# A change to a kernel

A Trainium2 kernel in Tile for eight cores. Each change is traced through the code before it is run; then its result is given, and at the end why.

## The inputs

From the reference program:

~~~python
D_MODEL = 2048
BATCH = 1
SEQ = 256
DEPTH = 1
CHUNK = 64
Q_BLOCK = 128
D_CONV = D_MODEL // 2
D_ATTN = D_MODEL - D_CONV
N_HEADS = 8
HEAD_DIM = D_ATTN // N_HEADS // 2
V_DIM = 2 * HEAD_DIM
CONV_WIDTH = 31
N_GROUPS = 4
EXPERTS_PER_GROUP = 8
N_EXPERTS = N_GROUPS * EXPERTS_PER_GROUP
TOP_K = 2
D_EXPERT = 512
D_Q = N_HEADS * 2 * HEAD_DIM
D_V = N_HEADS * V_DIM
D_IN = 2 * D_CONV + 2 * D_Q + D_V
EPS = 1e-6
kernel_name = "hymba_conformer_diffattn_hiermoe_block"
_drawn_inputs = setup_float32
def setup_float32(seed: int = 0) -> dict:
    key = jax.random.key(0)
    ks = jax.random.split(key, 24)
    nrm = lambda k, shape, s: jax.random.normal(k, shape, jnp.float32) * s
    L = DEPTH
    return {
        "x": nrm(ks[0], (BATCH, SEQ, D_MODEL), 1.0),
        "norm1_g": 1.0 + nrm(ks[1], (L, D_MODEL), 0.02),
        "w_in": nrm(ks[2], (L, D_MODEL, D_IN), D_MODEL ** -0.5),
        "conv_dw_kernel": nrm(ks[3], (L, CONV_WIDTH, D_CONV), CONV_WIDTH ** -0.5),
        "conv_dw_bias": nrm(ks[4], (L, D_CONV), 0.02),
        "conv_ln_g": 1.0 + nrm(ks[5], (L, D_CONV), 0.02),
        "conv_ln_b": nrm(ks[6], (L, D_CONV), 0.02),
        "q_norm_g": 1.0 + nrm(ks[7], (L, 2, HEAD_DIM), 0.02),
        "k_norm_g": 1.0 + nrm(ks[8], (L, 2, HEAD_DIM), 0.02),
        "lambda_q1": nrm(ks[9], (L, HEAD_DIM), 0.1),
        "lambda_k1": nrm(ks[10], (L, HEAD_DIM), 0.1),
        "lambda_q2": nrm(ks[11], (L, HEAD_DIM), 0.1),
        "lambda_k2": nrm(ks[12], (L, HEAD_DIM), 0.1),
        "subln_g": 1.0 + nrm(ks[13], (L, V_DIM), 0.02),
        "w_out": nrm(ks[14], (L, D_CONV + D_V, D_MODEL), (D_CONV + D_V) ** -0.5),
        "norm2_g": 1.0 + nrm(ks[15], (L, D_MODEL), 0.02),
        "w_group": nrm(ks[16], (L, D_MODEL, N_GROUPS), D_MODEL ** -0.5),
        "b_group": nrm(ks[17], (L, N_GROUPS), 0.01),
        "w_router": nrm(ks[18], (L, N_GROUPS, D_MODEL, EXPERTS_PER_GROUP), D_MODEL ** -0.5),
        "b_router": nrm(ks[19], (L, N_GROUPS, EXPERTS_PER_GROUP), 0.01),
        "w_gate": nrm(ks[20], (L, N_EXPERTS, D_MODEL, D_EXPERT), D_MODEL ** -0.5),
        "w_up": nrm(ks[21], (L, N_EXPERTS, D_MODEL, D_EXPERT), D_MODEL ** -0.5),
        "w_down": nrm(ks[22], (L, N_EXPERTS, D_EXPERT, D_MODEL), D_EXPERT ** -0.5),
    }
def setup_float32(seed=0):
    import zlib
    import numpy as np
    out = dict(_drawn_inputs(seed))
    spreads = {}
    factors = {'conv_ln_g': 7.878,
     'lambda_q1': 2.862,
     'lambda_k1': 4.396,
     'b_group': 26.112,
     'b_router': 15.378,
     'conv_ln_b': 6.842,
     'q_norm_g': 5.19,
     'k_norm_g': 4.46,
     'lambda_k2': 3.823,
     'subln_g': 7.346,
     'norm2_g': 3.041}
    for name, (base, spread) in spreads.items():
        noise = np.random.default_rng([zlib.crc32(name.encode()), seed]).standard_normal(out[name].shape)
        drawn = base * np.exp(spread * noise) if base else spread * noise
        out[name] = __import__('jax').numpy.asarray(drawn.astype(out[name].dtype))
    for name, factor in factors.items():
        out[name] = (out[name] * factor).astype(out[name].dtype)
    return out
def setup_inputs():
    return {k: jnp.asarray(v).astype(jnp.bfloat16) for k, v in setup_float32(0).items()}
~~~

## The kernel

This version passes the check below.

~~~python
import concourse.bass as bass
from concourse import mybir
from concourse.libnrt import PhysicalAddress
from concourse.replica_groups import get_dma_mask_from_physical, logical_to_physical_core_id
ALL = ("core_a", "core_b", "hbm")
BF = mybir.dt.bfloat16
F16 = mybir.dt.float16
F32 = mybir.dt.float32
OP = mybir.AluOpType
AF = mybir.ActivationFunctionType
AX = mybir.AxisListType
EPS = 1e-6
LAM0 = 0.2
BIG = 1e30
GROUPS = [list(range(8))]
C = 64
NL = 50
NR = 20
DEPTH = 4
def input_shard_spec():
    return {
        "conv_dw_kernel": (None, None, ALL),
        "conv_dw_bias": (None, ALL),
        "conv_ln_g": (None, ALL),
        "conv_ln_b": (None, ALL),
        "w_out": (None, None, ALL),
        "norm2_g": (None, ALL),
        "w_group": (None, ALL, None),
        "w_router": (None, None, ALL, None),
        "w_gate": (None, ALL, None, None),
        "w_up": (None, ALL, None, None),
        "w_down": (None, None, None, ALL),
    }
def kernel(tc, ins, outs):
    nc = tc.nc
    V, S, G, T = nc.vector, nc.scalar, nc.gpsimd, nc.tensor
    out = outs[0]
    def allgather(every, mine, pattern="R p f -> S p R f"):
        with tc.collective(replica_groups=GROUPS, shared_outs=[every], sems=1) as cc:
            (recv,) = cc.sems
            inc = cc.remote_dma_broadcast_einops(every, mine, remote_sem=recv, repeat=pattern)
            cc.wait_inc(recv, inc, acquire=[every])
    with (
        tc.sbuf_pool(name="wts", bufs=1) as wpool,
        tc.sbuf_pool(name="keep", bufs=1) as keep,
        tc.psum_pool(name="psA", bufs=2) as ps_tp,
        tc.psum_pool(name="psB", bufs=4) as ps_mm,
        tc.psum_pool(name="psC", bufs=1) as ps_acc,
    ):
        def bank(name, dt=F32, n=512):
            return ps_mm.tile([128, n], dt, name=name, tag="mm")
        def tbank(name, dt=F32, n=512):
            return ps_tp.tile([128, n], dt, name=name, tag="tp")
        identf = keep.tile([128, 128], F32, name="identf")
        identh = keep.tile([128, 128], F16, name="identh")
        identb = keep.tile([128, 128], BF, name="identb")
        onesf = keep.tile([128, 128], F32, name="onesf")
        mhalf = keep.tile([128, 8], F32, name="mhalf")
        tri = keep.tile([128, 128], F16, name="tri")
        onesh = keep.tile([128, 128], F16, name="onesh")
        iota_s = keep.tile([128, C], F16, name="iota_s")
        iota_p = keep.tile([128, 1], F32, name="iota_p")
        xs = keep.tile([128, 2, 256], BF, name="xs")
        h = keep.tile([128, 2, 256], F32, name="h")
        g2 = keep.tile([128, 256], BF, name="g2")
        rb = keep.tile([128, 36], F32, name="rb")
        all2a = keep.tile([128, 8, 74], F32, name="all2a")
        m2r = keep.tile([128, 2, 37], F32, name="m2r")
        mine2 = keep.tile([128, 2, 256], BF, name="mine2")
        def warm_pe(n):
            pw = tbank("pw", n=256)
            for _ in range(n):
                T.matmul(pw[:, 0:128], identb[:], identb[:], start=True, stop=True)
        ep_pool = tc.sbuf_pool(name="ep", bufs=1)
        ET = mybir.EngineType
        with ep_pool as ep, tc.manual_schedule(engines={ET.PE, ET.DVE, ET.Activation, ET.Pool}):
            wo = ep.tile([128, 16, 256], BF, name="wo")
            qk = ep.tile([128, 2, 256], F32, name="qk")
            qsq = ep.tile([128, 2, 4, 64], F32, name="qsq")
            qT = ep.tile([128, 2, 256], F32, name="qT")
            kT = ep.tile([128, 256], F32, name="kT")
            qss = ep.tile([128, 2, 4], F32, name="qss")
            qrs = ep.tile([128, 2, 4], F32, name="qrs")
            vt = ep.tile([128, 2, 128], F16, name="vt")
            hpad = ep.tile([128, 286], F16, name="hpad")
            thb = ep.tile([128, 256], F32, name="thb")
            yc = ep.tile([128, 2, 256], F32, name="yc")
            z = ep.tile([128, 256], F32, name="z")
            thz = ep.tile([128, 256], F32, name="thz")
            allc = ep.tile([128, 8, 256], F16, name="allc")
            nm = ep.tile([128, 2, 2], F32, name="nm")
            se = ep.tile([128, 2, 2], F32, name="se")
            pr = [ep.tile([128, 2, 128], F32, name="pr0"), ep.tile([128, 2, 256], F32, name="pr1")]
            am = [ep.tile([128, 128], F16, name="am0"), ep.tile([128, 256], F16, name="am1")]
            with tc.sbuf_pool(name="early1", bufs=1, side="right") as e1:
                x = e1.tile([128, 2, 2048], BF, name="x")
                win = e1.tile([128, 16, 5, 128], BF, name="win")
                xh = [e1.tile([128, 256], F16, name=f"xh{i}") for i in range(16)]
                xl = [e1.tile([128, 256], F16, name=f"xl{i}") for i in range(16)]
                for hf in range(2):
                    for t in range(2):
                        hs = slice(hf * 1024, hf * 1024 + 1024)
                        nc.sync.dma_start(out=x[:, t, hs], in_=ins["x"][0, t * 128 : (t + 1) * 128, hs])
                prm = ep.tile([53, 128], BF, name="prm")
                G.dma_start(out=prm[0:16, :], in_=ins["norm1_g"][0].rearrange("(k c) -> k c", c=128))
                nc.scalar.dma_start(out=prm[16:47, :], in_=ins["conv_dw_kernel"][0])
                G.dma_start(out=prm[47:48, :], in_=ins["conv_dw_bias"][:, :])
                nc.scalar.dma_start(out=prm[48:49, :], in_=ins["conv_ln_g"][:, :])
                G.dma_start(out=prm[49:50, :], in_=ins["conv_ln_b"][:, :])
                nc.scalar.dma_start(out=prm[50:51, :], in_=ins["subln_g"][:, :])
                G.memset(onesf[:], 1.0)
                G.affine_select(out=identf[:], in_=onesf[:], pattern=[[-1, 128]], compare_op=OP.is_equal, fill=0.0, base=0, channel_multiplier=1)
                G.dma_start(out=prm[51:53, :], in_=ins["norm2_g"][0].rearrange("(k c) -> k c", c=128))
                G.memset(mhalf[:], -0.5)
                gqkb = ep.tile([128, 256], BF, name="gqkb")
                pid_s = nc.sync.partition_id()
                wsrc = ins["w_in"][0].rearrange("(k p) c -> p k c", p=128)
                for j in (1, 0, 2, 3, 4):
                    if j == 2:
                        nc.sync.dma_start(out=gqkb[:, 0:128], in_=ins["q_norm_g"][0].flatten().partition_broadcast(128))
                        nc.sync.dma_start(out=gqkb[:, 128:256], in_=ins["k_norm_g"][0].flatten().partition_broadcast(128))
                    nc.sync.dma_start(out=win[:, :, j, :], in_=wsrc[:, :, bass.ds(pid_s * 128 + j * 1024, 128)])
                wosrc = ins["w_out"][0].rearrange("(k p) c -> p k c", p=128)
                for i in range(2):
                    nc.sync.dma_start(out=wo[:, i * 8 : i * 8 + 8, :], in_=wosrc[:, i * 8 : i * 8 + 8, :])
                nc.sync.dma_start(
                    out=xs[:], in_=ins["x"][0].rearrange("(t p) c -> p t c", p=128)[:, :, bass.ds(pid_s * 256, 256)]
                )
                pid_v = nc.vector.partition_id()
                V.tensor_copy(out=onesh[:], in_=onesf[:])
                V.tensor_copy(out=identb[:], in_=identf[:])
                V.tensor_copy(out=identh[:], in_=identf[:])
                warm = ep.tile([128, 1], F32, name="warm")
                S.activation(out=warm[:], in_=onesf[:, 0:1], func=AF.Exp)
                ss1 = ep.tile([128, 2, 2], F32, name="ss1")
                rs1 = ep.tile([128, 2], F32, name="rs1")
                jA = h[:].rearrange("p a b -> p (a b)").bitcast(BF)
                jV = qk[:].rearrange("p a b -> p (a b)").bitcast(BF)
                for hf in range(2):
                    hs = slice(hf * 1024, hf * 1024 + 1024)
                    S.activation(out=jA, in_=x[:, 0, hs], func=AF.Square, accum_out=ss1[:, 0, hf : hf + 1])
                    V.scalar_tensor_tensor(out=jV, in0=x[:, 1, hs], scalar=1.0, in1=x[:, 1, hs], op0=OP.mult, op1=OP.mult, accum_out=ss1[:, 1, hf : hf + 1])
                V.tensor_tensor(out=rs1[:], in0=ss1[:, :, 0], in1=ss1[:, :, 1], op=OP.add)
                V.tensor_scalar(out=rs1[:], in0=rs1[:], scalar1=1.0 / 2048, scalar2=EPS, op0=OP.mult, op1=OP.add)
                G.tensor_tensor(out=rs1[:], in0=rs1[:], in1=mhalf[:, 0:2], op=OP.pow)
                lamb = ep.tile([128, 4, 64], BF, name="lamb")
                for i, n in enumerate(("lambda_q1", "lambda_k1", "lambda_q2", "lambda_k2")):
                    nc.scalar.dma_start(out=lamb[:, i, :], in_=ins[n][0].partition_broadcast(128))
                warm_pe(24)
                pps = tbank("pps", BF, 54)
                T.transpose(pps[:, 0:53], prm[:], identb[0:53, 0:53])
                pt = ep.tile([128, 53], F32, name="pt")
                V.tensor_copy(out=pt[:], in_=pps[:, 0:53])
                cdiag = ep.tile([128, 31, 128], BF, name="cdiag")
                for j in range(10, 14):
                    V.tensor_scalar(out=cdiag[:, j, :], in0=identb[:], scalar1=pt[:, 16 + j : 17 + j], scalar2=None, op0=OP.mult)
                dhi = ep.tile([128, 2, 128], BF, name="dhi")
                dlo = ep.tile([128, 2, 128], BF, name="dlo")
                for t in range(2):
                    V.tensor_scalar(out=dhi[:, t, :], in0=identf[:], scalar1=rs1[:, t : t + 1], scalar2=None, op0=OP.mult)
                    V.scalar_tensor_tensor(out=dlo[:, t, :], in0=identf[:], scalar=rs1[:, t : t + 1], in1=dhi[:, t, :], op0=OP.mult, op1=OP.subtract)
                for j in range(14, 20):
                    V.tensor_scalar(out=cdiag[:, j, :], in0=identb[:], scalar1=pt[:, 16 + j : 17 + j], scalar2=None, op0=OP.mult)
                wrb = ep.tile([128, 2, 36], BF, name="wrb")
                wrg = ep.tile([128, 2, 36], F32, name="wrg")
                rbb = ep.tile([128, 36], BF, name="rbb")
                mq = ep.tile([128, 128], BF, name="mq")
                mk = ep.tile([128, 256], BF, name="mk")
                G.dma_start(out=g2[:], in_=ins["norm2_g"][0].partition_broadcast(128))
                G.dma_start(out=wrb[:, :, 0:4], in_=ins["w_group"][0].rearrange("(k p) c -> p k c", p=128))
                G.memset(mq[:], 0.0)
                G.memset(mq[0:1, 0:64], 1.0)
                G.memset(mk[:], 0.0)
                G.memset(mk[0:1, 192:256], -BIG)
                G.memset(hpad[:, 0:30], 0.0)
                G.memset(qT[:], 0.0)
                for k in range(2):
                    G.dma_start(
                        out=wrb[:, k, 4:36].rearrange("p (g c) -> p g c", g=4),
                        in_=ins["w_router"][0, :, k * 128 : (k + 1) * 128, :].rearrange("g p c -> p g c"),
                    )
                G.dma_start(out=rbb[:, 0:4], in_=ins["b_group"][0].partition_broadcast(128))
                G.dma_start(out=rbb[:, 4:36], in_=ins["b_router"][0].flatten().partition_broadcast(128))
                for j in range(10):
                    G.tensor_scalar(out=cdiag[:, j, :], in0=identb[:], scalar1=pt[:, 16 + j : 17 + j], scalar2=None, op0=OP.mult)
                pb_ = bank("pb_", n=256)
                pa_ = bank("pa_", n=256)
                def conv_proj(k):
                    for m, o in ((1, pb_), (0, pa_)):
                        T.matmul(o[:], win[:, k, m, :], xh[k][:], start=k == 0, stop=k == 15)
                for k2 in range(8):
                    xp = tbank("xp") if k2 % 4 < 2 else ps_acc.tile([128, 512], F32, name="xp", tag=f"acc{k2 % 2}")
                    for kk in range(2):
                        k = 2 * k2 + kk
                        for t in range(2):
                            o = xp[:, kk * 256 + t * 128 : kk * 256 + (t + 1) * 128]
                            T.matmul(o, x[:, t, k * 128 : (k + 1) * 128], dhi[:, t, :], start=True, stop=False)
                            T.matmul(o, x[:, t, k * 128 : (k + 1) * 128], dlo[:, t, :], start=False, stop=True)
                    for kk in range(2):
                        k = 2 * k2 + kk
                        S.mul(out=xh[k][:], in_=xp[:, kk * 256 : (kk + 1) * 256], mul=pt[:, k : k + 1])
                    for kk in range(2):
                        k = 2 * k2 + kk
                        V.scalar_tensor_tensor(out=xl[k][:], in0=xp[:, kk * 256 : (kk + 1) * 256], scalar=pt[:, k : k + 1], in1=xh[k][:], op0=OP.mult, op1=OP.subtract)
                    if k2 >= 2:
                        conv_proj(2 * k2 - 4)
                        conv_proj(2 * k2 - 3)
                for k in range(12, 16):
                    conv_proj(k)
                S.activation(out=thb[:], in_=pb_[:], func=AF.Tanh, scale=0.5)
                for j in range(20, 31):
                    V.tensor_scalar(out=cdiag[:, j, :], in0=identb[:], scalar1=pt[:, 16 + j : 17 + j], scalar2=None, op0=OP.mult)
                V.scalar_tensor_tensor(out=hpad[:, 30:286], in0=thb[:], scalar=1.0, in1=pa_[:], op0=OP.add, op1=OP.mult)
                pq = [bank("pq0", n=256), bank("pq1", n=256)]
                def proj(j, t, ks, lo):
                    src = xl if lo else xh
                    for k in ks:
                        T.matmul(
                            pq[j][:, t * 128 : (t + 1) * 128], src[k][:, t * 128 : (t + 1) * 128], win[:, k, 2 + j, :],
                            start=k == 0 and not lo, stop=k == 15 and lo,
                        )
                G.affine_select(out=tri[:], in_=onesh[:], pattern=[[1, 128]], compare_op=OP.is_gt, fill=0.0, base=0, channel_multiplier=-1)
                G.iota(iota_s[:], pattern=[[1, C]], base=0, channel_multiplier=0, allow_small_or_imprecise_dtypes=True)
                G.iota(iota_p[0:64, :], pattern=[[0, 1]], base=0, channel_multiplier=1, allow_small_or_imprecise_dtypes=True)
                G.iota(iota_p[64:128, :], pattern=[[0, 1]], base=0, channel_multiplier=1, allow_small_or_imprecise_dtypes=True)
                proj(0, 0, range(16), False)
                pc = bank("pc", n=256)
                for j in range(31):
                    T.matmul(pc[:], cdiag[:, j, :], hpad[:, j : j + 256], start=j == 0, stop=j == 30)
                S.activation(out=yc[:, 0, :], in_=pc[:], func=AF.Identity, scale=0.5, bias=pt[:, 47:48])
                S.activation(out=yc[:, 1, :], in_=yc[:, 0, :], func=AF.Square)
                proj(0, 0, range(16), True)
                proj(0, 1, range(16), False)
                pst = tbank("pst", n=4)
                for s in range(2):
                    for t in range(2):
                        T.matmul(pst[:, 2 * s + t : 2 * s + t + 1], yc[:, s, t * 128 : (t + 1) * 128], onesf[:, 0:1], start=True, stop=True)
                st_m = ep.tile([128, 4], F32, name="st_m")
                st_a = ep.tile([128, 8, 4], F32, name="st_a")
                S.mul(out=st_m[:], in_=pst[:], mul=1.0 / 1024)
                allgather(st_a[:], st_m[:])
                proj(0, 1, range(16), True)
                lnh = ep.tile([128, 2], F32, name="lnh")
                V.tensor_scalar(out=lnh[:], in0=pt[:, 48:50], scalar1=0.5, scalar2=None, op0=OP.mult)
                sg8 = ep.tile([128, 1], F32, name="sg8")
                V.tensor_scalar(out=sg8[:], in0=pt[:, 50:51], scalar1=1.0 - LAM0, scalar2=None, op0=OP.mult)
                gqk = ep.tile([128, 256], F32, name="gqk")
                V.tensor_scalar(out=gqk[:, 0:128], in0=gqkb[:, 0:128], scalar1=0.125, scalar2=None, op0=OP.mult)
                V.tensor_copy(out=gqk[:, 128:256], in_=gqkb[:, 128:256])
                def qk_square(j):
                    S.activation(out=qsq[:, j].rearrange("p a b -> p (a b)"), in_=pq[j][:], func=AF.Square)
                    V.tensor_reduce(out=qss[:, j, :], in_=qsq[:, j], axis=AX.X, op=OP.add)
                    V.tensor_scalar(out=qss[:, j, :], in0=qss[:, j, :], scalar1=1.0 / 64, scalar2=EPS, op0=OP.mult, op1=OP.add)
                    G.tensor_tensor(out=qrs[:, j, :], in0=qss[:, j, :], in1=mhalf[:, 0:4], op=OP.pow)
                    V.tensor_tensor(
                        out=qk[:, j, :].rearrange("p (t c) -> p t c", t=2),
                        in0=pq[j][:].rearrange("p (t c) -> p t c", t=2),
                        in1=gqk[:, j * 128 : (j + 1) * 128].unsqueeze(1).to_broadcast([128, 2, 128]),
                        op=OP.mult,
                    )
                def qk_scale(j):
                    V.tensor_tensor(
                        out=qk[:, j, :].rearrange("p (a b) -> p a b", b=64),
                        in0=qk[:, j, :].rearrange("p (a b) -> p a b", b=64),
                        in1=qrs[:, j, :].unsqueeze(2).to_broadcast([128, 4, 64]),
                        op=OP.mult,
                    )
                qk_square(0)
                proj(1, 0, range(16), False)
                proj(1, 0, range(16), True)
                proj(1, 1, range(16), False)
                qk_scale(0)
                pqk = tbank("pqk")
                def qk_transpose(j):
                    for t in range(2):
                        T.transpose(pqk[:, j * 256 + t * 128 : j * 256 + (t + 1) * 128], qk[:, j, t * 128 : (t + 1) * 128], identf[:])
                mine_c = ep.tile([128, 256], F16, name="mine_c")
                mine_a = ep.tile([128, 256], F16, name="mine_a")
                st = ep.tile([128, 4], F32, name="st")
                m2 = ep.tile([128, 2], F32, name="m2")
                var = ep.tile([128, 2], F32, name="var")
                lrs = ep.tile([128, 4], F32, name="lrs")
                V.tensor_reduce(out=st[:], in_=st_a[:].rearrange("p r c -> p c r"), axis=AX.X, op=OP.add)
                V.tensor_tensor(out=m2[:], in0=st[:, 0:2], in1=st[:, 0:2], op=OP.mult)
                V.scalar_tensor_tensor(out=var[:], in0=st[:, 2:4], scalar=EPS, in1=m2[:], op0=OP.add, op1=OP.subtract)
                G.tensor_tensor(out=lrs[:, 0:2], in0=var[:], in1=mhalf[:, 0:2], op=OP.pow)
                V.scalar_tensor_tensor(out=lrs[:, 2:4], in0=st[:, 0:2], scalar=-1.0, in1=lrs[:, 0:2], op0=OP.mult, op1=OP.mult)
                qk_transpose(0)
                pln = bank("pln")
                for i in range(4):
                    T.matmul(pln[:, i * 128 : (i + 1) * 128], lrs[:, i : i + 1].to_broadcast([128, 128]), identf[:], start=True, stop=True)
                proj(1, 1, range(16), True)
                V.tensor_copy(out=qT[0:64, 0, :], in_=pqk[0:64, 0:256])
                V.tensor_copy(out=qT[64:128, 1, :], in_=pqk[64:128, 0:256])
                qk_square(1)
                V.tensor_tensor(out=z[:], in0=yc[:, 0, :], in1=pln[:, 0:256], op=OP.mult)
                V.tensor_tensor(out=z[:], in0=z[:], in1=pln[:, 256:512], op=OP.add)
                qk_scale(1)
                S.activation(out=thz[:], in_=z[:], func=AF.Tanh, scale=lnh[:, 0:1], bias=lnh[:, 1:2])
                V.tensor_scalar(out=z[:], in0=z[:], scalar1=lnh[:, 0:1], scalar2=lnh[:, 1:2], op0=OP.mult, op1=OP.add)
                V.scalar_tensor_tensor(out=mine_c[:], in0=thz[:], scalar=1.0, in1=z[:], op0=OP.add, op1=OP.mult)
                allgather(allc[:], mine_c[:])
                pv = bank("pv", n=256)
                for t in range(2):
                    for k in range(16):
                        T.matmul(pv[:, t * 128 : (t + 1) * 128], xh[k][:, t * 128 : (t + 1) * 128], win[:, k, 4, :], start=k == 0, stop=k == 15)
                qk_transpose(1)
                S.copy(out=kT[:], in_=pqk[:, 256:512])
                S.copy(out=vt[:].rearrange("p t c -> p (t c)"), in_=pv[:])
            with tc.sbuf_pool(name="mid", bufs=1, side="right", reuse_waits="tile") as e2:
                alla = e2.tile([128, 8, 256], F16, name="alla")
                hT = e2.tile([128, 2, 256], F32, name="hT")
                hsq = e2.tile([128, 2, 256], F32, name="hsq")
                ps_s = [bank("ps_s0", n=256), bank("ps_s1")]
                for t in range(2):
                    n = 128 * (t + 1)
                    for r in range(2):
                        T.matmul(ps_s[t][:, r * n : (r + 1) * n], qT[:, r, t * 128 : (t + 1) * 128], kT[:, 0:n], start=True, stop=False)
                        T.matmul(ps_s[t][:, r * n : (r + 1) * n], mq[:], mk[:, 256 - n : 256], start=False, stop=True)
                phT = [ps_acc.tile([128, 256], F32, name=f"phT{d}", tag=f"acc{d}") for d in range(2)]
                def out_T(s, al, first):
                    for d in range(2):
                        ds_ = slice(d * 128, (d + 1) * 128)
                        for r in range(8):
                            T.matmul(phT[d][:], wo[:, s * 8 + r, ds_], al[:, r, :], start=first and r == 0, stop=not first and r == 7)
                            if first and r == 0:
                                for t in range(2):
                                    T.matmul(phT[d][:, t * 128 : (t + 1) * 128], xs[:, t, ds_], identb[:], start=False, stop=False, skip_group_check=True)
                def out_N(t, s, al, first):
                    for r in range(8):
                        T.matmul(ph[t][:], al[:, r, t * 128 : (t + 1) * 128], wo[:, s * 8 + r, :], start=first and r == 0, stop=not first and r == 7)
                out_T(0, allc, True)
                lamp = ep.tile([128, 2, 64], F32, name="lamp")
                lv = lamb[:].rearrange("p (a b) c -> p a b c", b=2)
                V.tensor_tensor(out=lamp[:], in0=lv[:, :, 0, :], in1=lv[:, :, 1, :], op=OP.mult)
                lsum = ep.tile([128, 2], F32, name="lsum")
                V.tensor_reduce(out=lsum[:], in_=lamp[:], axis=AX.X, op=OP.add)
                lexp = ep.tile([128, 2], F32, name="lexp")
                S.activation(out=lexp[:], in_=lsum[:], func=AF.Exp)
                nlam = ep.tile([128, 1], F32, name="nlam")
                for t in range(2):
                    n = 128 * (t + 1)
                    V.tensor_reduce(out=nm[:, t, :], in_=ps_s[t][:].rearrange("p (r n) -> p r n", r=2), axis=AX.X, op=OP.max, negate=True)
                    if t == 0:
                        V.scalar_tensor_tensor(out=nlam[:], in0=lexp[:, 1:2], scalar=-LAM0, in1=lexp[:, 0:1], op0=OP.add, op1=OP.subtract)
                    for r in range(2):
                        S.activation(out=pr[t][:, r, :], in_=ps_s[t][:, r * n : (r + 1) * n], func=AF.Exp, bias=nm[:, t, r : r + 1], accum_out=se[:, t, r : r + 1])
                for t in range(2):
                    V.reciprocal(out=se[:, t, :], in_=se[:, t, :])
                    V.tensor_tensor(out=se[:, t, 1:2], in0=se[:, t, 1:2], in1=nlam[:], op=OP.mult)
                    V.tensor_scalar(out=pr[t][:, 0, :], in0=pr[t][:, 0, :], scalar1=se[:, t, 0:1], scalar2=None, op0=OP.mult)
                    V.scalar_tensor_tensor(out=am[t][:], in0=pr[t][:, 1, :], scalar=se[:, t, 1:2], in1=pr[t][:, 0, :], op0=OP.mult, op1=OP.add)
                for k in range(2):
                    V.tensor_scalar(out=wrg[:, k, :], in0=wrb[:, k, :], scalar1=pt[:, 51 + k : 52 + k], scalar2=None, op0=OP.mult)
                V.tensor_copy(out=rb[:], in_=rbb[:])
                pat = tbank("pat", F16, 384)
                T.transpose(pat[:, 0:128], am[0][:], identh[:])
                T.transpose(pat[:, 128:256], am[1][:, 0:128], identh[:])
                T.transpose(pat[:, 256:384], am[1][:, 128:256], identh[:])
                aT = ep.tile([128, 3, 128], F16, name="aT")
                V.tensor_copy(out=aT[:].rearrange("p a b -> p (a b)"), in_=pat[:])
                po = bank("po", n=256)
                T.matmul(po[:, 0:128], aT[:, 0, :], vt[:, 0, :], start=True, stop=True)
                T.matmul(po[:, 128:256], aT[:, 1, :], vt[:, 0, :], start=True, stop=False)
                T.matmul(po[:, 128:256], aT[:, 2, :], vt[:, 1, :], start=False, stop=True)
                ph = [bank(f"ph{t}", n=256) for t in range(2)]
                for t in range(2):
                    out_N(t, 0, allc, True)
                oss = ep.tile([128, 2], F32, name="oss")
                ors = ep.tile([128, 2], F32, name="ors")
                on = ep.tile([128, 2, 128], F16, name="on")
                jk1 = ep.tile([128, 128], F32, name="jk1")
                for t in range(2):
                    S.activation(out=jk1[:], in_=po[:, t * 128 : (t + 1) * 128], func=AF.Square, accum_out=oss[:, t : t + 1])
                V.tensor_scalar(out=oss[:], in0=oss[:], scalar1=1.0 / 128, scalar2=EPS, op0=OP.mult, op1=OP.add)
                G.tensor_tensor(out=ors[:], in0=oss[:], in1=mhalf[:, 0:2], op=OP.pow)
                pot = tbank("pot", F16, 256)
                for t in range(2):
                    V.tensor_scalar(out=on[:, t, :], in0=po[:, t * 128 : (t + 1) * 128], scalar1=ors[:, t : t + 1], scalar2=None, op0=OP.mult)
                    T.transpose(pot[:, t * 128 : (t + 1) * 128], on[:, t, :], identh[:])
                S.mul(out=mine_a[:], in_=pot[:], mul=sg8[:])
                allgather(alla[:], mine_a[:])
                out_T(1, alla, False)
                out_N(0, 1, alla, False)
                V.tensor_copy(out=hT[:, 0, :], in_=phT[0][:])
                S.activation(out=hsq[:, 0, :], in_=phT[0][:], func=AF.Square)
                V.tensor_copy(out=hT[:, 1, :], in_=phT[1][:])
                S.activation(out=hsq[:, 1, :], in_=phT[1][:], func=AF.Square)
                plg = tbank("plg", n=74)
                for t in range(2):
                    tt = slice(t * 128, (t + 1) * 128)
                    for d in range(2):
                        T.matmul(plg[:, t * 37 : t * 37 + 36], hT[:, d, tt], wrg[:, d, :], start=d == 0, stop=d == 1)
                    for d in range(2):
                        T.matmul(plg[:, t * 37 + 36 : t * 37 + 37], hsq[:, d, tt], onesf[:, 0:1], start=d == 0, stop=d == 1)
                V.tensor_tensor(out=h[:, 0, :], in0=ph[0][:], in1=xs[:, 0, :], op=OP.add)
                V.tensor_tensor(out=mine2[:, 0, :], in0=h[:, 0, :], in1=g2[:], op=OP.mult)
                V.tensor_copy(out=m2r[:].rearrange("p t c -> p (t c)"), in_=plg[:])
                allgather(all2a[:], m2r[:].rearrange("p t c -> p (t c)"))
                out_N(1, 1, alla, False)
                for t in range(2):
                    if t == 1:
                        V.tensor_tensor(out=h[:, t, :], in0=ph[t][:], in1=xs[:, t, :], op=OP.add)
                        V.tensor_tensor(out=mine2[:, t, :], in0=h[:, t, :], in1=g2[:], op=OP.mult)
        wr_pool = tc.sbuf_pool(name="wtsR", bufs=1, side="right", reuse_waits="tile")
        with wr_pool as wrp, tc.sbuf_pool(name="late", bufs=1, reuse_waits="tile") as lp:
            wp = []
            dmas = []
            def wload(dst_shape, src):
                i = len(wp)
                pool, slot = (wrp, i) if NL <= i < NL + NR else (wpool, i % (NL + NR))
                w = pool.tile(dst_shape, BF, name=f"w{slot}", tag=f"w{slot}")
                ins_ = nc.sync.dma_start(out=w[:], in_=src)
                if i >= DEPTH:
                    tc.add_manual_dep(
                        ins_.ins, dmas[i - DEPTH],
                        mybir.DependencyInfo(mybir.DependencyClass.Sync, mybir.DependencyReason.DATA), reason="bounded load queue",
                    )
                dmas.append(ins_.ins.name)
                wp.append(w)
            for e in range(4):
                for name in ("w_gate", "w_up"):
                    src = ins[name][0, e].rearrange("(k p) c -> p k c", p=128)
                    for kk in range(8):
                        wload([128, 2, 512], src[:, 2 * kk : 2 * kk + 2, :])
            dsrc = ins["w_down"][0].rearrange("(r l) (k p) c -> l p r k c", l=4, p=128)
            for l in range(4):
                for r in range(8):
                    wload([128, 4, 256], dsrc[l][:, r])
            all2 = lp.tile([128, 8, 512], BF, name="all2")
            allgather(all2[:], mine2[:].rearrange("p t c -> p (t c)"))
            a2f = all2a[:].rearrange("p r (t c) -> p t c r", t=2)
            L = lp.tile([128, 2, 37], F32, name="L")
            V.tensor_reduce(out=L[:, :, 36], in_=a2f[:, :, 36, :], axis=AX.X, op=OP.add)
            v2 = lp.tile([128, 2], F32, name="v2")
            rs2 = lp.tile([128, 2], F32, name="rs2")
            V.tensor_scalar(out=v2[:], in0=L[:, :, 36], scalar1=1.0 / 2048, scalar2=EPS, op0=OP.mult, op1=OP.add)
            G.tensor_tensor(out=rs2[:], in0=v2[:], in1=mhalf[:, 0:2], op=OP.pow)
            for t in range(2):
                V.tensor_reduce(out=L[:, t, 0:36], in_=a2f[:, t, 0:36, :], axis=AX.X, op=OP.add)
            lg = lp.tile([128, 2, 36], F32, name="lg")
            for t in range(2):
                V.scalar_tensor_tensor(out=lg[:, t, :], in0=L[:, t, 0:36], scalar=rs2[:, t : t + 1], in1=rb[:], op0=OP.mult, op1=OP.add)
            gm = lp.tile([128, 2], F32, name="gm")
            V.tensor_reduce(out=gm[:], in_=lg[:, :, 0:4], axis=AX.X, op=OP.max)
            gd = lp.tile([128, 2, 4], F32, name="gd")
            V.tensor_tensor(out=gd[:], in0=lg[:, :, 0:4], in1=gm[:].unsqueeze(2).to_broadcast([128, 2, 4]), op=OP.subtract)
            ge = lp.tile([128, 2, 4], F32, name="ge")
            S.activation(out=ge[:], in_=gd[:], func=AF.Exp)
            gs = lp.tile([128, 2], F32, name="gs")
            V.tensor_reduce(out=gs[:], in_=ge[:], axis=AX.X, op=OP.add)
            pen = lp.tile([128, 2, 4], F32, name="pen")
            V.tensor_scalar(out=pen[:], in0=gd[:], scalar1=0.0, scalar2=-BIG, op0=OP.is_lt, op1=OP.mult)
            em = lp.tile([128, 2, 32], F32, name="em")
            for t in range(2):
                V.tensor_tensor(
                    out=em[:, t, :].rearrange("p (a b) -> p a b", b=8),
                    in0=lg[:, t, 4:36].rearrange("p (a b) -> p a b", b=8),
                    in1=pen[:, t, :].unsqueeze(2).to_broadcast([128, 4, 8]),
                    op=OP.add,
                )
            m8 = lp.tile([128, 2, 8], F32, name="m8")
            for t in range(2):
                V.max(out=m8[:, t, :], in_=em[:, t, :])
            sel = lp.tile([128, 2, 32], F16, name="sel")
            exd = lp.tile([128, 2, 33], F32, name="exd")
            for t in range(2):
                V.tensor_scalar(out=sel[:, t, :], in0=em[:, t, :], scalar1=m8[:, t, 1:2], scalar2=None, op0=OP.is_ge)
                V.tensor_scalar(out=exd[:, t, 0:32], in0=em[:, t, :], scalar1=m8[:, t, 0:1], scalar2=None, op0=OP.subtract)
            V.tensor_tensor(out=exd[:, :, 32], in0=m8[:, :, 1], in1=m8[:, :, 0], op=OP.subtract)
            ex = lp.tile([128, 2, 33], F32, name="ex")
            S.activation(out=ex[:], in_=exd[:], func=AF.Exp)
            den = lp.tile([128, 2], F32, name="den")
            V.scalar_tensor_tensor(out=den[:], in0=ex[:, :, 32], scalar=1.0, in1=gs[:], op0=OP.add, op1=OP.mult)
            V.reciprocal(out=den[:], in_=den[:])
            ppos = tbank("ppos", n=64)
            T.matmul(ppos[:, 0:32], tri[:], sel[:, 0, :], start=True, stop=True)
            T.matmul(ppos[:, 32:64], tri[:], sel[:, 1, :], start=True, stop=False)
            T.matmul(ppos[:, 32:64], onesh[:], sel[:, 0, :], start=False, stop=True)
            pcb = lp.tile([128, 2, 2, 32], F32, name="pcb")
            V.scalar_tensor_tensor(out=pcb[:, :, 0, :], in0=ppos[:].rearrange("p (t c) -> p t c", t=2), scalar=1.0, in1=sel[:], op0=OP.add, op1=OP.mult)
            V.tensor_scalar(out=pcb[:, :, 0, :], in0=pcb[:, :, 0, :], scalar1=-1.0, scalar2=None, op0=OP.add)
            for t in range(2):
                V.scalar_tensor_tensor(out=pcb[:, t, 1, :], in0=ex[:, t, 0:32], scalar=den[:, t : t + 1], in1=sel[:, t, :], op0=OP.mult, op1=OP.mult)
            pown = lp.tile([128, 2, 2, 4], F16, name="pown")
            V.tensor_copy(out=pown[:], in_=pcb[:, :, :, bass.ds(pid_v * 4, 4)])
            pg = lp.tile([128, 2, 4, C], F16, name="pg")
            oh = lp.tile([128, 2, 4, C], F16, name="oh")
            for t in range(2):
                V.tensor_tensor(
                    out=oh[:, t], in0=iota_s[:].unsqueeze(1).to_broadcast([128, 4, C]),
                    in1=pown[:, t, 0, :].unsqueeze(2).to_broadcast([128, 4, C]), op=OP.is_equal,
                )
                V.tensor_scalar(out=pg[:, t], in0=oh[:, t], scalar1=rs2[:, t : t + 1], scalar2=None, op0=OP.mult)
            tg = lp.tile([128, 16, 256], BF, name="tg", tag="tg")
            for k2 in range(8):
                pt_ = bank("ptg")
                for kk in range(2):
                    for t in range(2):
                        T.matmul(
                            pt_[:, kk * 256 : (kk + 1) * 256],
                            all2[:, k2, t * 256 + kk * 128 : t * 256 + (kk + 1) * 128],
                            pg[:, t].rearrange("p e s -> p (e s)"),
                            start=t == 0,
                            stop=t == 1,
                        )
                if k2 % 2:
                    S.copy(out=tg[:, 2 * k2 : 2 * k2 + 2, :].rearrange("p a b -> p (a b)"), in_=pt_[:])
                else:
                    V.tensor_copy(out=tg[:, 2 * k2 : 2 * k2 + 2, :].rearrange("p a b -> p (a b)"), in_=pt_[:])
            pcT = lp.tile([32, 256], F16, name="pcT")
            ppc = tbank("ppc", n=256)
            for t in range(2):
                T.transpose(ppc[0:32, t * 128 : (t + 1) * 128], pcb[:, t, 0, :], identf[:])
            S.copy(out=pcT[:], in_=ppc[0:32, :])
            sc = lp.tile([128, 16, 256], BF, name="sc")
            bcs = lp.tile([128, 4, C], F32, name="bcs")
            def build_sc(i):
                pb = bank("pb", n=256) if i % 2 else tbank("pb", n=256)
                for u in range(2):
                    b0 = 8 * (i % 4) + i // 4 + 4 * u
                    T.matmul(pb[u * 64 : (u + 1) * 64, :], identh[0:32, b0 : b0 + 1].to_broadcast([32, 64]), pcT[:], start=True, stop=True)
                V.tensor_scalar(out=sc[:, i, :], in0=pb[:], scalar1=iota_p[:], scalar2=None, op0=OP.is_equal)
            def build_bcs():
                pbc = bank("pbc", n=256)
                for e in range(4):
                    for t in range(2):
                        T.matmul(pbc[:, e * C : (e + 1) * C], pown[:, t, 1, e : e + 1].to_broadcast([128, 128]), oh[:, t, e, :], start=t == 0, stop=t == 1)
                S.copy(out=bcs[:].rearrange("p e s -> p (e s)"), in_=pbc[:])
            acc = [ps_acc.tile([128, 256], F32, name=f"accm{t}", tag=f"acc{t}") for t in range(2)]
            hid = lp.tile([128, 4, 4 * C], BF, name="hid")
            hall = [lp.tile([128, 8, 4 * C], BF, name=f"hall{l}") for l in range(4)]
            sg = lp.tile([128, 2, 4 * C], F32, name="sg")
            ysb = lp.tile([128, 8, 256], BF, name="ysb")
            def gate_up(e, sc_from=-1):
                pgu = bank("pgu")
                for m in range(2):
                    for j in range(4):
                        if sc_from >= 0 and j == 0:
                            for i in range(4):
                                build_sc(sc_from + m * 4 + i)
                        for k in range(16):
                            T.matmul(
                                pgu[:, m * 256 + j * C : m * 256 + (j + 1) * C],
                                wp[e * 16 + m * 8 + k // 2][:, k % 2, j * 128 : (j + 1) * 128],
                                tg[:, k, e * C : (e + 1) * C],
                                start=k == 0,
                                stop=k == 15,
                            )
                S.activation(out=sg[:, e % 2, :], in_=pgu[:, 0:256], func=AF.Silu)
                V.tensor_tensor(
                    out=sg[:, e % 2, :].rearrange("p (j s) -> p j s", j=4), in0=sg[:, e % 2, :].rearrange("p (j s) -> p j s", j=4),
                    in1=bcs[:, e, :].unsqueeze(1).to_broadcast([128, 4, C]), op=OP.mult,
                )
                V.tensor_tensor(out=hid[:, e, :], in0=sg[:, e % 2, :], in1=pgu[:, 256:512], op=OP.mult)
                allgather(hall[e][:], hid[:, e, :])
            def down(q):
                l, i = divmod(q, 4)
                py = bank("py", n=256)
                for j in range(4):
                    for u in range(2):
                        r = 2 * i + u
                        T.matmul(py[u * 64 : (u + 1) * 64, :], hall[l][:, r, j * C : (j + 1) * C], wp[64 + l * 8 + r][:, j, :], start=j == 0, stop=j == 3)
                if i % 2:
                    S.copy(out=ysb[:, q % 8, :], in_=py[:])
                else:
                    V.tensor_copy(out=ysb[:, q % 8, :], in_=py[:])
            def scatter(q):
                for t in range(2):
                    T.matmul(acc[t][:], sc[:, q, t * 128 : (t + 1) * 128], ysb[:, q % 8, :], start=q == 0, stop=q == 15)
            with tc.manual_schedule(engines={ET.PE, ET.DVE, ET.Activation}):
                build_bcs()
                gate_up(0)
                gate_up(1, 0)
                gate_up(2, 8)
                gate_up(3)
                for q in range(16):
                    down(q)
                    if q in (4, 8, 12):
                        for p in range(q - 4, q):
                            scatter(p)
                    if q == 14:
                        scatter(12)
                        scatter(13)
                    if q == 15:
                        scatter(14)
                scatter(15)
            fin = lp.tile([128, 2, 256], BF, name="fin")
            fall = lp.tile([128, 2, 8, 256], BF, name="fall", tag="tg")
            G.memset(fall[:], 0.0)
            for t in range(2):
                V.tensor_tensor(out=fin[:, t, :], in0=acc[t][:], in1=h[:, t, :], op=OP.add)
            with tc.collective(replica_groups=GROUPS, shared_outs=[fall[:]], sems=2) as cc:
                for arm in tc.SwitchCoreId([ET.Pool]):
                    rank = arm.logical % 8
                    phys = [logical_to_physical_core_id(arm.logical - rank + r, arm.node_id_4) for r in range(8)]
                    root = PhysicalAddress.from_phys(phys[0], node_id=arm.node_id_4)
                    if rank == 0:
                        cc.wait_entry_barrier(synchronizes=[fall[:]])
                    for t in range(2):
                        if rank:
                            cc.remote_dma(
                                fall[:, t, rank, :], fin[:, t, :], remote_sem=cc.sems[t], pid=root.pnc, routing_id=root.rid,
                                dma_engine_mask=get_dma_mask_from_physical(phys[rank], phys[0]),
                            )
                        else:
                            G.tensor_copy(out=fall[:, t, 0, :], in_=fin[:, t, :])
                    if rank == 0:
                        inc = sum(get_dma_mask_from_physical(p, phys[0]).bit_count() for p in phys[1:])
                        for t in range(2):
                            cc.wait_inc(cc.sems[t], inc, acquire=[fall[:, t]])
            for t in range(2):
                nc.sync.dma_start(
                    out=out[0, t * 128 : (t + 1) * 128, :].rearrange("p (r c) -> p r c", r=8),
                    in_=fall[:, t],
                )
~~~

## The check

Each version is built for the chip and then run in the instruction-level simulator with its race detector on. The run must end, and the outputs must be finite and agree with the reference within bounds. A version can fail by a data race, a semaphore race, a deadlock, NaN or inf, wrong values, a read of memory that it has not written, or a refusal by the build. The simulator fills memory that was never written with NaN and refuses most reads of bytes that still belong to an earlier tile. Tile gives a tile its slot at its first write; tiles of one tag take their slots in the order in which the code first writes them, while other ready work may be reordered; a deadlock over slots is found when the kernel is built.

## Change 1, to the kernel above

~~~diff
--- before.py
+++ after.py
@@ -424,9 +424,10 @@
                     for kk in range(8):
                         wload([128, 2, 512], src[:, 2 * kk : 2 * kk + 2, :])
             dsrc = ins["w_down"][0].rearrange("(r l) (k p) c -> l p r k c", l=4, p=128)
-            for l in range(4):
-                for r in range(8):
-                    wload([128, 4, 256], dsrc[l][:, r])
+            dq = [(l, r) for l in range(4) for r in range(8)]
+            n_early = NL + NR + 16 - 64
+            for l, r in dq[:n_early]:
+                wload([128, 4, 256], dsrc[l][:, r])
             all2 = lp.tile([128, 8, 512], BF, name="all2")
             allgather(all2[:], mine2[:].rearrange("p t c -> p (t c)"))
             a2f = all2a[:].rearrange("p r (t c) -> p t c r", t=2)
@@ -482,6 +483,14 @@
             V.tensor_scalar(out=pcb[:, :, 0, :], in0=pcb[:, :, 0, :], scalar1=-1.0, scalar2=None, op0=OP.add)
             for t in range(2):
                 V.scalar_tensor_tensor(out=pcb[:, t, 1, :], in0=ex[:, t, 0:32], scalar=den[:, t : t + 1], in1=sel[:, t, :], op0=OP.mult, op1=OP.mult)
+            mx = lp.tile([128, 1], F32, name="mx")
+            mxf = lp.tile([1, 1], F32, name="mxf")
+            mxi = lp.tile([1, 1], mybir.dt.int32, name="mxi")
+            V.tensor_reduce(out=mx[:], in_=pcb[:, :, 0, :], axis=AX.XY, op=OP.max)
+            pmx = tbank("pmx", n=128)
+            T.transpose(pmx[0:1, :], mx[:], identf[:])
+            V.tensor_reduce(out=mxf[:], in_=pmx[0:1, :], axis=AX.X, op=OP.max)
+            V.tensor_copy(out=mxi[:], in_=mxf[:])
             pown = lp.tile([128, 2, 2, 4], F16, name="pown")
             V.tensor_copy(out=pown[:], in_=pcb[:, :, :, bass.ds(pid_v * 4, 4)])
             pg = lp.tile([128, 2, 4, C], F16, name="pg")
@@ -515,23 +524,30 @@
             S.copy(out=pcT[:], in_=ppc[0:32, :])
             sc = lp.tile([128, 16, 256], BF, name="sc")
             bcs = lp.tile([128, 4, C], F32, name="bcs")
-            def build_sc(i):
+            def build_sc(i, slot=None, base=None):
                 pb = bank("pb", n=256) if i % 2 else tbank("pb", n=256)
                 for u in range(2):
                     b0 = 8 * (i % 4) + i // 4 + 4 * u
                     T.matmul(pb[u * 64 : (u + 1) * 64, :], identh[0:32, b0 : b0 + 1].to_broadcast([32, 64]), pcT[:], start=True, stop=True)
-                V.tensor_scalar(out=sc[:, i, :], in0=pb[:], scalar1=iota_p[:], scalar2=None, op0=OP.is_equal)
-            def build_bcs():
+                V.tensor_scalar(out=sc[:, i if slot is None else slot, :], in0=pb[:], scalar1=(iota_p if base is None else base)[:], scalar2=None, op0=OP.is_equal)
+            def build_bcs(dst):
                 pbc = bank("pbc", n=256)
                 for e in range(4):
                     for t in range(2):
                         T.matmul(pbc[:, e * C : (e + 1) * C], pown[:, t, 1, e : e + 1].to_broadcast([128, 128]), oh[:, t, e, :], start=t == 0, stop=t == 1)
-                S.copy(out=bcs[:].rearrange("p e s -> p (e s)"), in_=pbc[:])
+                S.copy(out=dst[:].rearrange("p e s -> p (e s)"), in_=pbc[:])
             acc = [ps_acc.tile([128, 256], F32, name=f"accm{t}", tag=f"acc{t}") for t in range(2)]
             hid = lp.tile([128, 4, 4 * C], BF, name="hid")
             hall = [lp.tile([128, 8, 4 * C], BF, name=f"hall{l}") for l in range(4)]
             sg = lp.tile([128, 2, 4 * C], F32, name="sg")
             ysb = lp.tile([128, 8, 256], BF, name="ysb")
+            def swiglu(pgu, scale, e, dst):
+                S.activation(out=sg[:, e % 2, :], in_=pgu[:, 0:256], func=AF.Silu)
+                V.tensor_tensor(
+                    out=sg[:, e % 2, :].rearrange("p (j s) -> p j s", j=4), in0=sg[:, e % 2, :].rearrange("p (j s) -> p j s", j=4),
+                    in1=scale[:, e, :].unsqueeze(1).to_broadcast([128, 4, C]), op=OP.mult,
+                )
+                V.tensor_tensor(out=hid[:, dst, :], in0=sg[:, e % 2, :], in1=pgu[:, 256:512], op=OP.mult)
             def gate_up(e, sc_from=-1):
                 pgu = bank("pgu")
                 for m in range(2):
@@ -547,12 +563,7 @@
                                 start=k == 0,
                                 stop=k == 15,
                             )
-                S.activation(out=sg[:, e % 2, :], in_=pgu[:, 0:256], func=AF.Silu)
-                V.tensor_tensor(
-                    out=sg[:, e % 2, :].rearrange("p (j s) -> p j s", j=4), in0=sg[:, e % 2, :].rearrange("p (j s) -> p j s", j=4),
-                    in1=bcs[:, e, :].unsqueeze(1).to_broadcast([128, 4, C]), op=OP.mult,
-                )
-                V.tensor_tensor(out=hid[:, e, :], in0=sg[:, e % 2, :], in1=pgu[:, 256:512], op=OP.mult)
+                swiglu(pgu, bcs, e, e)
                 allgather(hall[e][:], hid[:, e, :])
             def down(q):
                 l, i = divmod(q, 4)
@@ -568,9 +579,65 @@
             def scatter(q):
                 for t in range(2):
                     T.matmul(acc[t][:], sc[:, q, t * 128 : (t + 1) * 128], ysb[:, q % 8, :], start=q == 0, stop=q == 15)
+            bcf = lp.tile([128, 4, C], F32, name="bcf")
+            posr = lp.tile([128, 2, 4], F16, name="posr")
+            ipr = lp.tile([128, 1], F32, name="ipr")
+            tgf = ysb[:].rearrange("p a b -> p (a b)").rearrange("p (k s) -> p k s", s=C)
+            def overflow(rnd):
+                V.tensor_scalar(out=posr[:], in0=pown[:, :, 0, :], scalar1=float(-C * rnd), scalar2=None, op0=OP.add)
+                V.tensor_scalar(out=ipr[:], in0=iota_p[:], scalar1=float(C * rnd), scalar2=None, op0=OP.add)
+                for t in range(2):
+                    V.tensor_tensor(
+                        out=oh[:, t], in0=iota_s[:].unsqueeze(1).to_broadcast([128, 4, C]),
+                        in1=posr[:, t, :].unsqueeze(2).to_broadcast([128, 4, C]), op=OP.is_equal,
+                    )
+                    V.tensor_scalar(out=pg[:, t], in0=oh[:, t], scalar1=rs2[:, t : t + 1], scalar2=None, op0=OP.mult)
+                build_bcs(bcf)
+                for l in range(4):
+                    for k in range(16):
+                        ptf = bank("ptf", n=C)
+                        for t in range(2):
+                            T.matmul(
+                                ptf[:], all2[:, k // 2, t * 256 + (k % 2) * 128 : t * 256 + (k % 2) * 128 + 128], pg[:, t, l, :],
+                                start=t == 0, stop=t == 1,
+                            )
+                        V.tensor_copy(out=tgf[:, k, :], in_=ptf[:])
+                    pgf = bank("pgf")
+                    for m, name in ((0, "w_gate"), (1, "w_up")):
+                        wsrc_ = ins[name][0, l].rearrange("(k p) c -> p k c", p=128)
+                        for j in range(4):
+                            wb = hall[1 + j % 2][:].rearrange("p a b -> p (a b)").rearrange("p (k c) -> p k c", c=128)
+                            nc.scalar.dma_start(out=wb, in_=wsrc_[:, :, j * 128 : (j + 1) * 128])
+                            for k in range(16):
+                                T.matmul(pgf[:, m * 256 + j * C : m * 256 + (j + 1) * C], wb[:, k, :], tgf[:, k, :], start=k == 0, stop=k == 15)
+                    swiglu(pgf, bcf, l, 1)
+                    allgather(hall[3][:], hid[:, 1, :])
+                    for i in range(4):
+                        wb = hall[1 + i % 2][:].rearrange("p a b -> p (a b)").rearrange("p (u k c) -> p u k c", u=2, k=4)
+                        for u in range(2):
+                            nc.scalar.dma_start(out=wb[:, u], in_=dsrc[l][:, 2 * i + u])
+                        py = bank("pyf", n=256)
+                        for u in range(2):
+                            for j in range(4):
+                                T.matmul(py[u * 64 : (u + 1) * 64, :], hall[3][:, 2 * i + u, j * C : (j + 1) * C], wb[:, u, j, :], start=j == 0, stop=j == 3)
+                        S.copy(out=sc[:, 0, :], in_=py[:])
+                        build_sc(l * 4 + i, 1, ipr)
+                        pa = bank("paf")
+                        for t in range(2):
+                            T.matmul(pa[:, t * 256 : (t + 1) * 256], sc[:, 1, t * 128 : (t + 1) * 128], sc[:, 0, :], start=True, stop=True)
+                        V.tensor_tensor(
+                            out=h[:].rearrange("p t c -> p (t c)"), in0=h[:].rearrange("p t c -> p (t c)"), in1=pa[:], op=OP.add,
+                        )
             with tc.manual_schedule(engines={ET.PE, ET.DVE, ET.Activation}):
-                build_bcs()
+                build_bcs(bcs)
                 gate_up(0)
+            over = nc.values_load(mxi[0:1, 0:1], engines=[ET.PE, ET.DVE, ET.Activation, ET.Pool, ET.SP])
+            with tc.If(over >= C):
+                for rnd in range(1, 4):
+                    overflow(rnd)
+            for l, r in dq[n_early:]:
+                wload([128, 4, 256], dsrc[l][:, r])
+            with tc.manual_schedule(engines={ET.PE, ET.DVE, ET.Activation}):
                 gate_up(1, 0)
                 gate_up(2, 8)
                 gate_up(3)
@@ -587,7 +654,6 @@
                 scatter(15)
             fin = lp.tile([128, 2, 256], BF, name="fin")
             fall = lp.tile([128, 2, 8, 256], BF, name="fall", tag="tg")
-            G.memset(fall[:], 0.0)
             for t in range(2):
                 V.tensor_tensor(out=fin[:, t, :], in0=acc[t][:], in1=h[:, t, :], op=OP.add)
             with tc.collective(replica_groups=GROUPS, shared_outs=[fall[:]], sems=2) as cc:
~~~

### Trace

1. The hunks in order.
   - The w_down loads are split. `n_early = NL + NR + 16 - 64` go out early and the rest after the new branch (tags w0..w49 and wtsR).
   - New tiles `mx`, `mxf`, `mxi` and PSUM tile `pmx` (tag tp) form the largest position.
   - `build_sc` gains `slot`/`base`, `build_bcs` gains `dst`, and `swiglu` is factored out.
   - New tiles `bcf`, `posr`, `ipr`, the view `tgf` on `ysb`, and the function `overflow`, which uses `hall[1..3]`, `sc[:, 0:2]`, `hid[:, 1]`, `oh`, `pg`, `h` and tag mm.
   - `values_load`, `tc.If(over >= C)`, the late loads, and a second manual block.
   - `G.memset(fall[:], 0.0)` is deleted.

2. Weight slots. n_early = 50 + 20 + 16 - 64 = 22, so loads 0..85 precede the branch. Load 0 takes w0, load 49 takes w49, loads 50..69 take wtsR, load 70 takes w0 and load 85 takes w15. Loads 70..85 need the release of `wp[0..15]`, read only by `gate_up(0)` (index e*16+m*8+k//2, at most 15), which stands before the branch. Could SP be stuck before the branch on something behind it? Load 86 would need w16, read by `gate_up(1)` after the branch, and load 86 is issued after the branch. The last load, 95, takes w25, also expert 1. No cycle is visible; the split count is exact. Order into `wp` is still l-major, so `wp[64 + l*8 + r]` holds.

3. Load 86 reuses w16 before `gate_up(1)` in code order. Is the old tile lost? A release depends on all accessors of the old tile, and the original also listed all loads before any reader. Closed by `wp.append(w)`, which keeps each reader on its own tile.

4. The maximum. `V.tensor_reduce(out=mx[:], in_=pcb[:, :, 0, :], axis=AX.XY, op=OP.max)` reduces [128,2,32] to [128,1]. `T.transpose(pmx[0:1, :], mx[:], identf[:])` gives 1 x 128 fp32 in one bank. VectorE reads that bank with one PSUM input, and `mxi` is written whole by a converting copy. All operands start at partition 0. Positions are integers or -1, at most 255, so the int32 value is exact. `pmx` takes one of two tp slots between `ppos` and `ppc`, both short-lived.

5. Is the branch uniform over cores? `em`, `sel` and `ppos` come from `all2a`, which is gathered identically, so every core takes the same side. Since the unmodified kernel agrees with the reference at 64 slots, no selected token was dropped in a way that mattered. The branch is then most likely not taken, with `over` below 64. Exact counts cannot be formed on paper.

6. The body, for rnd = 1, l = 0, in case it is taken. `posr = pos - 64` is compared with `iota_s`, and unselected -1 becomes -65, matching nothing. `tgf` is 8*256 = 2048 elements as 16 x 64. `wb` for gate is 2048 elements as 16 x 128; for down, 2 x 4 x 256 = 2048. Four `bank` slots serve `pgf`, then `pyf`, `pb` and `paf`, at most three live. `h` is accumulated before `fin` reads it. `hall[0]` holds round 0's gather and is not touched; `hall[1..3]`, `sc` and `ysb` are rewritten after the branch by `gate_up(1)` onward, `build_sc` and `down`. The middle trips (l = 1, 2) and rnd = 3 differ only in offsets.

7. Space. In bytes: wts 50*2048 = 102400; wtsR 40960; keep 9696. The late pool was 56192 with small tiles rounded to 32. New tiles add 1024 + 5*32 = 1184, giving 57376. The sum is 210432. The Trainium skill's SBUF page gives about 208 KiB usable, so about 2,400 bytes remain. It fits.

8. The deleted memset. Who writes `fall` now? In the rank 0 arm, `G.tensor_copy(out=fall[:, t, 0, :], ...)` writes r = 0 and peers write r = 1..7. The wait `cc.wait_inc(cc.sems[t], inc, acquire=[fall[:, t]])` covers t = 0 and 1. All 2 x 8 x 256 elements on core 0 are therefore covered.

9. Cores 1 to 7. Rank 3, for example, runs only `cc.remote_dma(fall[:, t, rank, :], fin[:, t, :], ... pid=root.pnc ...)`, whose destination is the root's memory. No line writes rank 3's own `fall`: no copy, no incoming DMA, no acquire. Does it read it? The final `nc.sync.dma_start(... in_=fall[:, t])` stands outside `SwitchCoreId`, so every core reads all of `fall`, 8 x 256 per partition for each t.

10. What are those bytes? `fall` has `tag="tg"`, so its 16*256*2 = 8192-byte slot is the one `tg` held. On rank 3 they are the gathered activations of an earlier tile. Could `shared_outs=[fall[:]]` count as a write on every core? In `allgather`, each core's `every` really is filled by the broadcast and acquired; here the only acquire is under `if rank == 0`. The printed lines show no such write, and the deleted memset was the only one on seven cores. Whether the builder marks shared outputs as initialised is not shown.

11. Did the memset also order something? It waited for `tg`'s last reader, `gate_up(3)`. The collective still names `fall` in `shared_outs`, so peers' writes likely stay behind the slot change. No separate race appears.

12. Weighing. The branch, slots and space close. The remaining fault is certain on every schedule: cores 1 to 7 store a `fall` that nothing on them has written, in bytes last owned by `tg`. The simulator is forecast to refuse that read at the output DMA. The main doubt is whether the collective's declaration of `fall` counts as initialising it.

Verdict before the run: it reads memory that it has not written, or goes out of bounds (chance of passing: 20 in 100).

### Result

The version read memory that it had not written, or went out of bounds.

~~~text
concourse.bass_interp.WorkerFailure: Worker process crashed during simulation: 2 (exit code 1), 3 (exit code 1), 4 (exit code 1), 5 (exit code 1), 6 (exit code 1), 7 (exit code 1)
Worker 2 raised RuntimeError: Attempt to read data for sbuf tensor fall_5558 (id: 248) accessed memory that's potentially conflicting with
- tg_1141 (line 504, id: 223)
(The other workers' errors are in this exception's `raised`, and on stderr.)
~~~

## Trying a fix

Steps 8 to 10 found this fault: the deleted `G.memset(fall[:], 0.0)` was the only write of `fall` on cores 1 to 7. Workers 2 to 7 crashed, and worker 2's message names `fall_5558` read over `tg_1141`, the earlier tile of tag `tg`, as the output DMA would.

~~~diff
--- before.py
+++ after.py
@@ -655,4 +655,5 @@
             fin = lp.tile([128, 2, 256], BF, name="fin")
             fall = lp.tile([128, 2, 8, 256], BF, name="fall", tag="tg")
+            G.memset(fall[:], 0.0)
             for t in range(2):
                 V.tensor_tensor(out=fin[:, t, :], in0=acc[t][:], in1=h[:, t, :], op=OP.add)
~~~

The memset again writes all 2 x 8 x 256 elements per partition on every core, after the last reader of `tg` and before the collective, as in the passing kernel. It takes no new space. Every core reached the end far enough to read `fall`, so the build, the weight slots and the branch appear sound. What remains is a value error or a race that the crash hid, chiefly around the moved loads; that risk looks small. Chance of passing: 88 in 100.

The patched version passed the check.

The run confirms that writing `fall` on every core removes the refused read; the patched version was not run on a chip. The patch cures the fault, giving up only the change's deletion of the memset. Rank 0 does not need the memset to have its bytes written; whether it needs its ordering was not tested. On ranks 1 to 7 the final store now reads defined zeros, not a gathered result. A memset in the arms of ranks 1 to 7 is another place, which was not tried. "Every core reached the end far enough to read `fall`" is not shown: the crash list omits workers 1 and 8.

## Why change 1 failed

The rule given with the check decides it: the simulator refuses most reads of bytes that still belong to an earlier tile. Before the change the memset wrote `fall` on every core. `cc.wait_inc` supplies no bytes. On a chip ranks 1 to 7 would store stale `tg` values; whether their `out` counts is not printed, so harm is unclear.

The trace in hindsight. The forecast was right, and for the real cause. Step 9 decided it, with step 10 naming the slot. Step 6 is wrong on two details that do not touch the cause: `tgf` splits 2048 elements into 32 x 64, of which the code uses the first 16 rows, not 16 x 64; and for even `i`, `build_sc` takes `pb` from `tbank`, so not every `pb` uses a `bank` slot, and step 1's list omits tag tp.

The result settles step 12's doubt: listing `fall` in `shared_outs` does not count as writing it. The build also reached simulation, so no slot deadlock or lack of space stopped it, as steps 2 and 7 held. Step 5's "most likely not taken" was a guess that both runs leave open, so the pass does not show that the body of `overflow` ran. Step 11's claim that peers' writes stay behind the slot change is left open too: the failing run, which had no memset, stopped on the unwritten read, and the patched version has the memset back.

To carry over. When a fill of a gathered tile is removed, check on each core separately that something writes every byte that core later reads, above all where arms send to one root but the final store runs on all cores and the tile reuses a tag.
